# A change to a kernel

A Trainium2 kernel in raw Bass. Each change is traced through the code before it is run; then its result is given, and at the end why.

## The inputs

From the reference program:

~~~python
D_MODEL = 1024
BATCH = 1
SEQ = 256
DEPTH = 2
N_A_LAYERS = max(1, DEPTH // 2)
N_B_LAYERS = DEPTH - N_A_LAYERS
DIFF_HEADS = 8
DIFF_QK_DIM = 64
DIFF_V_DIM = 2 * DIFF_QK_DIM
T5_BUCKETS = 32
T5_MAX_DISTANCE = 128
MLA_HEADS = 16
MLA_QK_NOPE = 128
MLA_QK_ROPE = 64
MLA_V_DIM = 128
MLA_Q_LORA = 512
MLA_KV_LORA = 256
ROPE_BASE = 10000.0
D_FF = 2816
CONV_WIDTH = 3
PLE_DIM = 256
Q_BLOCK = 128
RMS_EPS = 1e-6
NEG_INF = -1e30
POS_OFFSET_MAX = 1024
GRID_W = 64
CTX_LEN = 256
N_MIXERS = 2
HEAD_DIM = 64
NORM_EPS = 1e-6
ATTN_SCALE = HEAD_DIM ** -0.5
A_HEADS = 16
A_KV_HEADS = 4
A_GROUP = A_HEADS // A_KV_HEADS
A_WIDTH = A_HEADS * HEAD_DIM
A_KV_WIDTH = A_KV_HEADS * HEAD_DIM
A_IN = 2 * A_WIDTH + 2 * A_KV_WIDTH
ROPE_THETA = 10000.0
ROPE_AXIS_DIM = HEAD_DIM // 2
ROPE_HALF = ROPE_AXIS_DIM // 2
B_HEADS = 16
B_WIDTH = B_HEADS * HEAD_DIM
B_IN = 4 * B_WIDTH
WIN_R = 8
WIN_C = 16
N_A_LAYERS_2 = (DEPTH + N_MIXERS - 1) // N_MIXERS
N_B_LAYERS_2 = DEPTH // N_MIXERS
def setup_inputs(seed=0):
    out = dict(first_inputs(seed))
    for name, value in second_inputs(seed + 1).items():
        if name != "x":
            out[name + "_2"] = value
    return out
def setup_inputs(seed=0):
    import zlib
    import numpy as np
    out = dict(_drawn_inputs(seed))
    spreads = {}
    factors = {'a_lam_k1': 8.0,
     'a_lam_q2': 8.0,
     'kv_norm': 4.726,
     'ckv_norm': 4.801,
     'k_nope_norm': 8.0,
     'k_pe_norm': 8.0,
     'b_cq_norm': 8.0,
     'b_q_nope_norm': 8.0,
     'b_q_pe_norm': 8.0,
     'ffn_conv_b': 3.682,
     'ple_norm': 6.194,
     'ctx_2': 4.431,
     'norm_g_2': 8.0,
     'b_mod_2': 8.0,
     'a_q_norm_g_2': 8.0,
     'a_k_norm_g_2': 8.0,
     'b_rpb_2': 64.0,
     'final_norm_g_2': 7.911}
    for name, (base, spread) in spreads.items():
        noise = np.random.default_rng([zlib.crc32(name.encode()), seed]).standard_normal(out[name].shape)
        drawn = base * np.exp(spread * noise) if base else spread * noise
        out[name] = __import__('jax').numpy.asarray(drawn.astype(out[name].dtype))
    for name, factor in factors.items():
        out[name] = (out[name] * factor).astype(out[name].dtype)
    return out
~~~

## The kernel

This version passes the check below. Parts that the changes do not touch are left out, as marked.

~~~python
import math
from contextlib import ExitStack
import numpy as np
import concourse.bass as bass
from concourse import mybir
F32 = mybir.dt.float32
F32R = mybir.dt.float32r
BF16 = mybir.dt.bfloat16
I32 = mybir.dt.int32
ACT = mybir.ActivationFunctionType
ALU = mybir.AluOpType
AX = mybir.AxisListType.X
P = 128
T = 256
D = 1024
KD = D // P
FF = 2816
FT = FF // P
PT = 8
PW = PT * P
RAWS = 6
SPL = 3
EPS = 1e-6
NEG = -1e30
LAM_INIT = 0.8 - 0.6 * math.exp(0.0)
STEPS = 31
G32 = 32
# ... lines 28 to 34 stand in the diff
for _name, _m in STREAM:
    START[_name] = _n
    _n += _m
# ... lines 38 to 44 stand in the diff
for _name, _m in UNITS:
    U0[_name] = _n
    _n += _m
VCOLS = [("attn0", 8), ("attn1", 8), ("kvn", 8), ("ffn0", 8), ("ffn1", 8), ("ple0", 8), ("ple1", 8),
         ("aq", 1), ("ak", 1), ("sub", 1), ("lamv", 4), ("ckv", 2), ("knope", 1), ("kpe", 1), ("cq", 4), ("qnope", 1),
         ("qpe", 1), ("cw0_0", 44), ("cw1_0", 44), ("cw2_0", 44), ("cb_0", 44),
         ("cw0_1", 44), ("cw1_1", 44), ("cw2_1", 44), ("cb_1", 44),
         ("c", 8), ("cc", 8), ("ng0", 8), ("ng1", 8), ("bm0", 24), ("bm1", 24), ("a2q", 1), ("a2k", 1), ("fin", 8),
         ("invf", 1)]
VC = {}
# ... lines 55 to 61 left out
CC = {}
# ... lines 63 to 67 left out
TOKEN = ([("dq", 0, 8, 4), ("ckv", 0, 8, 3)] + [("uqp", g, 4, 2) for g in range(2)] + [("uqn", g, 4, 2) for g in range(4)]
# ... lines 69 to 71 left out
for _name, _g, _k, _m in TOKEN:
    _p += _m
    TEND.append(_p)
    TBLK.append(_b)
    TVAL.append(_v)
    if _name == "ukv":
        _v += 2
# ... lines 79 to 84 stand in the diff
AU0, AJ0 = {}, {}
_u = _j = 0
for _s in ("l0", "l1", "a", "b"):
    AU0[_s], AJ0[_s] = _u, _j
    _u += AT_UNITS[_s]
# ... lines 90 to 103 left out
def program(nc, wst, vec, cst, x_t, ctx_t, p_t, pos, pos4, tab, rpb, lam4, grow, y_t):
    with ExitStack() as ctx:
        def sb(name, shape, dt=F32):
            return ctx.enter_context(nc.sbuf_tensor(name, shape, dt))
        def sem(name):
            return ctx.enter_context(nc.semaphore(name))
        RAW = sb("RAW", [P, RAWS, PW])
        WH = sb("WH", [P, SPL, PW], F32R)
        WL = sb("WL", [P, SPL, PW], F32R)
# ... lines 113 to 115 left out
        M = sb("M", [P, 14336])
        B = sb("B", [P, 8192])
        V = sb("V", [P, NV])
        C = sb("C", [P, NC])
        ATP = sb("ATP", [P, 2, 512])
# ... lines 121 to 125 left out
        RCOL = sb("RCOL", [P, 2])
        CS = sb("CS", [P, 2, T])
        SM = sb("SM", [P, 104])
# ... lines 129 to 133 left out
        mv = M[:, :]
# ... lines 135 to 161 left out
        PG = ATP[:, :, :]
# ... lines 163 to 167 left out
        Q2 = mv[:, 0:4096].rearrange("p (n t) -> p n t", t=512)
        K2 = mv[:, 4096:8192].rearrange("p (n t) -> p n t", t=512)
        V2 = mv[:, 8192:12288].rearrange("p (n c) -> p n c", n=4)
        Z2 = B[:, 0:4096].rearrange("p (n t) -> p n t", t=512)
        QB = mv[:, 0:2048].rearrange("p (n t) -> p n t", t=T)
        ZB = mv[:, 2048:4096].rearrange("p (n t) -> p n t", t=T)
        NB = B[:, :].rearrange("p (a h k) -> p a h k", a=2, h=16)
# ... lines 175 to 180 stand in the diff
        ROT = C[:, CC["rot"]:CC["rot"] + P]
        ROT2 = C[:, CC["rot2"]:CC["rot2"] + P]
        CAUSAL = C[:, CC["causal"]:CC["causal"] + P]
        NBM = C[:, CC["nbm"]:CC["nbm"] + 64]
        SEL = C[0:4, CC["sel"]:CC["sel"] + 2]
        COS2 = C[:, CC["cos2"]:CC["cos2"] + T]
        SIN2 = C[:, CC["sin2"]:CC["sin2"] + T]
        EPSC = SM[:, 0:1]
        LAM = SM[:, 1:2]
        SUBG = SM[:, 2:3]
        XT_OUT = mv[:, 0:2048].rearrange("p (n t) -> p n t", t=T)
        def col(name, i=0):
            return V[:, VC[name] + i:VC[name] + i + 1]
        PRB = [ATP[:, :, :], RSQ[:, :, :], HSQ[:, :, :]]
        TMP = [HRS[:, 0, 0:T], HRS[:, 1, 0:T]]
        QG = {"l0": SM[:, 8:9], "l1n": SM[:, 9:10], "l1p": SM[:, 10:11], "a": SM[:, 11:12]}
# ... lines 197 to 211 left out
        def token_sum(b, n):
            return SM[:, 56 + 8 * (b % 2):56 + 8 * (b % 2) + n]
        def token_scale(b, n):
            return SM[:, 16 + 8 * (b % 2):16 + 8 * (b % 2) + n]
# ... lines 216 to 219 left out
        G = [ctx.enter_context(nc.psum_tensor(f"G{i}", [P, 512], F32)) for i in range(2)]
        AA = ctx.enter_context(nc.psum_tensor("A", [P, 2048], F32))
        RO = ctx.enter_context(nc.psum_tensor("R", [P, 1024], F32))
        A = [AA[:, 512 * i:512 * i + 512] for i in range(4)]
        R, O = RO[:, 0:512], RO[:, 512:1024]
        ST = [R, O]
        w_raw = [sem(f"w_raw{i}") for i in range(RAWS)]
        w_hi, w_lo, w_used = sem("w_hi"), sem("w_lo"), sem("w_used")
        bank_free = [sem("bank_free0"), sem("bank_free1")]
# ... lines 229 to 233 left out
        tm_mm, tm_sq, tm_ss, tm_rt, tm_rc, tm_ap, tm_tr, tm_ev, tm_xl, tm_v, in_row = (
            sem("tm_mm"), sem("tm_sq"), sem("tm_ss"), sem("tm_rt"), sem("tm_rc"), sem("tm_ap"), sem("tm_tr"),
            sem("tm_ev"), sem("tm_xl"), sem("tm_v"), sem("in_row"))
        row_sq, row_mm, row_rt, row_ok = sem("row_sq"), sem("row_mm"), sem("row_rt"), sem("row_ok")
        row_tr, row_col = sem("row_tr"), sem("row_col")
        hn_sq, hn_mm, hn_rt, hn_rc, hn_ok = (sem("hn_sq"), sem("hn_mm"), sem("hn_rt"),
                                                    sem("hn_rc"), sem("hn_ok"))
        rp_mm, rp_a, rp_b, rp_ok = sem("rp_mm"), sem("rp_a"), sem("rp_b"), sem("rp_ok")
# ... lines 242 to 258 left out
        XS = {}
        n = 0
        for name, m in (("l0", 8), ("l0_o", 8), ("ffn0", 8), ("pg0", 8), ("l1", 16),
                        ("ffn1", 8), ("pg1", 8), ("a", 16), ("b", 16)):
            n += m
            XS[name] = n
        RSW = {}
        n = k = 0
        for name, m in (("l0", 4), ("ffn0", 4), ("pg0", 4), ("l1", 4), ("ffn1", 4), ("pg1", 4),
                        ("a", 4), ("ac", 4), ("b", 4), ("bc", 4), ("fin", 4)):
# ... lines 269 to 276 stand in the diff
        block = ctx.enter_context(nc.Block())
        @block.sync
        def _(sp):
            sp.dma_start(V[:, :], vec).then_inc(in_vec, 16)
            def panel(p, slot, freed):
                if freed is not None:
# ... lines 283 to 302 left out
        def _(pe):
            mm = nc.tensor.matmul
            def take(p):
                pe.wait_ge(w_hi, p + 1)
                pe.wait_ge(w_lo, p + 1)
            def mm3(out, lh, ll, rh, rl, start, stop):
                mm(out, lh, rh, start=start, stop=False, skip_group_check=True)
                mm(out, lh, rl, start=False, stop=False, skip_group_check=True)
                return mm(out, ll, rh, start=False, stop=stop, skip_group_check=True)
            def wtile(slot, i, n=1):
                return WH[:, slot, i * P:(i + n) * P], WL[:, slot, i * P:(i + n) * P]
            def bank(u):
                if u >= 2:
                    pe.wait_ge(bank_free[u % 2], u // 2)
                return G[u % 2]
            def x_come(fresh, k, kt, per=1):
                if fresh is not None:
                    pe.wait_ge(x_hi, fresh - per * (kt - 1 - k))
                    pe.wait_ge(x_lo, fresh - per * (kt - 1 - k))
            def gemm_unit(u, p, first, kt, x, ncol, width=T, xh=XH, xl=XL, fresh=None, per=1):
                out = bank(u)
                i = first
                for c in range(ncol):
                    for k in range(kt):
# ... lines 327 to 330 left out
                        wh, wl = wtile((p + i // PT) % SPL, i % PT)
# ... lines 332 to 336 left out
            def value_unit(u, p, tts):
                nb = len(tts) // 2
                outs = [bank(u + b) for b in range(nb)]
                for k in range(KD):
                    if k % 4 == 0:
                        take(p + k // 4)
                    wh, wl = wtile((p + k // 4) % SPL, 2 * (k % 4), 2)
                    for n, tt in enumerate(tts):
                        if nb == 1:
                            xh, xl = XH[:, k, tt * P:(tt + 1) * P], XL[:, k, tt * P:(tt + 1) * P]
                        else:
                            xh, xl = X2H[:, k, tt * P:(tt + 1) * P], X2L[:, k, tt * P:(tt + 1) * P]
                        m = mm3(outs[n // 2][:, (n % 2) * T:(n % 2 + 1) * T], xh, xl, wh, wl,
                                k == 0 and n % 2 == 0, k == KD - 1)
                    if k % 4 == 3:
                        m.then_inc(w_used, 1)
# ... lines 353 to 365 left out
            def col_stats(name):
                n0, m, _ = RSW[name]
                for i in range(m):
                    pe.wait_ge(row_sq, n0 + i + 1)
                    for j in range(2):
                        for tt in range(2):
                            k = mm(R[:, 2 * tt:2 * tt + 2], RSQ[:, (n0 + i) % 2, j * T + tt * P:j * T + tt * P + P],
                                   ONES[:, 0:2], start=(i == 0 and j == 0 and tt == 0), stop=(i == m - 1 and j == 1),
                                   skip_group_check=True)
                    k.then_inc(row_mm, 1)
            def token_unit(u, x, width, per, fresh=None, midway=None):
# ... lines 377 to 382 left out
                for k in range(kt):
# ... lines 384 to 387 left out
                    wh, wl = (w[:, p % SPL, (k % per) * width:(k % per + 1) * width] for w in (WH, WL))
# ... lines 389 to 407 left out
            def head_stat(c, ones):
                pe.wait_ge(hn_sq, c + 1)
                if c >= 2:
                    pe.wait_ge(hn_rt, c - 1)
                mm(ST[c % 2][:, :], ones, HSQ[:, c % 2, :], start=True, stop=True,
                   skip_group_check=True).then_inc(hn_mm, 1)
            def rotate(r, rot, src, banks=A):
                if r >= 2:
                    pe.wait_ge(rp_a, r - 1)
                mm(banks[r % 2][:, 0:T], rot, src, start=True, stop=True, skip_group_check=True).then_inc(rp_mm, 1)
            def attention(s, scores, value):
                units = attn_units(s)
                width = 1 if s == "l0" else 2
# ... lines 421 to 444 left out
            def distances(c):
# ... lines 446 to 450 left out
                for j in range(16):
                    for i in range(3):
                        mm(near[:, 16 * j:16 * j + 16], STEP[c][:, j * T:j * T + P],
                           TABB[:, i, 0:2, :].rearrange("p g h -> p (g h)"), start=(i == 0), stop=(i == 2),
                           skip_group_check=True)
                    for i in range(3):
                        m = mm(far[:, 32 * j:32 * j + 32], STEP[c][:, j * T + P:(j + 1) * T],
                               TABB[:, i, :, :].rearrange("p g h -> p (g h)"), start=(i == 0), stop=(i == 2),
                               skip_group_check=True)
# ... lines 460 to 505 left out
            def ffn(layer):
# ... lines 507 to 509 left out
                def hidden(par, pslot, bslot, free, p, fresh=None):
                    pe.wait_ge(bank_free[bslot], free)
                    for c in range(2):
                        take(p + c)
                        for k in range(KD):
                            if c == 0:
                                x_come(fresh, k, KD)
                            wh, wl = wtile((pslot + c) % SPL, k)
# ... lines 518 to 520 left out
                def down(par, pslot, ready, p, first, last):
                    take(p)
                    pe.wait_ge(f_h, ready)
                    for c in range(KD):
                        wh, wl = wtile(pslot % SPL, c)
# ... lines 526 to 556 left out
            for u, (name, g, kt, panels) in enumerate(TOKEN):
# ... lines 558 to 570 left out
                if 4 <= u <= 8:
                    for r in range(2 * u - 8, min(2 * u - 6, 9)):
                        pe.wait_ge(tm_ev, 4 if r == 0 else 6 + 2 * ((r - 1) // 4))
                        rotate(r, ROT, KP if r == 0 else QP[:, r - 1, :], ST)
            def scores_l1(out, unit):
                p, qt, nk, *_ = unit
                for c in range(2):
                    mm(out[c][:, 0:nk * P], QT[:, 2 * p + c, qt * P:(qt + 1) * P], KN[:, 2 * p + c, 0:nk * P],
                       start=True, stop=False, skip_group_check=True)
                for c in range(2):
                    m = mm(out[c][:, 0:nk * P], QP[64 * c:64 * c + 64, p, qt * P:(qt + 1) * P],
                           KP[64 * c:64 * c + 64, 0:nk * P], start=False, stop=True, skip_group_check=True)
                return m
            def value_l1(out, pt, unit):
                p = unit[0]
                for c in range(2):
                    for k in range(2):
                        hd = 2 * p + c
                        m = mm(out[:, c * T + k * P:(c + 1) * T], VA[:, k, hd * P:(hd + 1) * P], pt[:, c, k, k * P:T],
                               start=(c == 0 and k == 0), stop=(k == 1), skip_group_check=True)
                return m
            pe.wait_ge(tm_ev, TBLOCKS)
            pe.wait_ge(tm_v, TVALS)
            pe.wait_ge(rp_ok, RP["a_k"])
            attention("l1", scores_l1, value_l1)
            pe.wait_ge(at_g, AJ0["a"])
            for u in range(4):
                gemm_unit(U0["l1_o"] + u, START["l1_o"] + 4 * u, 0, 16, 0, 2)
            ffn(1)
            ple(1)
            def modulation(layer):
                def turned(tiles, rows):
# ... lines 603 to 605 left out
                    for t in tiles:
                        m = mm(O[:, 2 * t:2 * t + 2], YS[:, t * P:(t + 1) * P], SEL, start=True, stop=True,
                               skip_group_check=True)
# ... lines 609 to 611 left out
                for g in range(3):
# ... lines 613 to 615 left out
                    for k in range(KD):
# ... lines 617 to 620 left out
                        for w in (WH, WL):
                            for half in range(2):
                                m = mm(y[half][0:4, :], CCH[:, k, :], w[:, p % SPL, 512 * half:512 * half + 512],
                                       start=(k == 0 and w is WH), stop=(k == KD - 1 and w is WL),
                                       skip_group_check=True)
                        m.then_inc(w_used, 1)
                turned(range(2 * KD, 3 * KD), 6 * layer + 6).then_inc(m_mm, 1)
            def gemm_wide(tag, n, fresh=None):
                for u in range(n):
                    gemm_unit(U0[tag] + u, START[tag] + u, 0, KD, 0, 1, 512, X2H, X2L, fresh if u == 0 else None, 2)
                    yield u
# ... lines 632 to 651 stand in the diff
                for c in range(2):
                    m = mm(out[c][:, 0:nk * P], Q2[64 * c:64 * c + 64, t, qt * P:(qt + 1) * P],
                           K2[64 * c:64 * c + 64, t // 4, k0:512], start=True, stop=True, skip_group_check=True)
                return m
            def value_a(out, pt, unit):
                t, qt, nk, *_ = unit
                for k in range(nk):
                    for c in range(2):
                        kv = 2 * (t // 4) + c
# ... lines 661 to 668 stand in the diff
            pe.wait_ge(at_o, AT_JOBS["a"])
            for u in gemm_wide("a_o", 8):
                pass
            row_stats("b")
            row_stats("bc", O)
            modulation(1)
            for u in gemm_wide("b_k", 8, XS["b"]):
                pass
            for u in range(4):
                out = U0["b_q"] + u
                gemm_unit(out, START["b_q"] + 2 * u, 0, KD, 0, 2, T, X2H[:, :, 0:T], X2L[:, :, 0:T])
            for g in range(4):
                value_unit(U0["b_v"] + 2 * g, START["b_v"] + 2 * g, (0, 1, 2, 3))
# ... lines 682 to 705 left out
        def _(dv):
# ... lines 707 to 717 left out
            def ahead(p):
                while nxt[0] < min(p + SPL, NPAN):
                    split_lo(nxt[0], nxt[0] % SPL, nxt[0] % RAWS)
                    nxt[0] += 1
            def used(p):
                dv.wait_ge(w_used, p)
            def row_factor(name, buf):
                i = RSW[name][2]
                dv.wait_ge(row_rt, i + 1)
                v.reciprocal(RST[:, buf, :], RST[:, buf, :]).then_inc(row_ok, 1)
                dv.wait_ge(row_ok, i + 1)
            xn = [0]
            def x_rest(src, gain, xb, n):
                for k in range(n):
                    xn[0] += 1
                    dv.wait_ge(x_hi, xn[0])
                    v.scalar_tensor_tensor(XL[:, xb + k, :], src[:, k, :], col(gain, k),
                                           XH[:, xb + k, :].bitcast(F32), ALU.mult, ALU.subtract).then_inc(x_lo, 1)
            def two(u):
                return G[u % 2][:, :].rearrange("p (a t) -> p a t", a=2)
            def evac(u, end, dst, buf):
                used(end)
                v.tensor_tensor(dst, two(u), bc(RST[:, buf, :], 2), ALU.mult).then_inc(bank_free[u % 2], 1)
            def evac_plain(u, end, dst):
                used(end)
                v.tensor_copy(dst, G[u % 2][:, :]).then_inc(bank_free[u % 2], 1)
            def head_apply(c, dst, gain, w=512):
                dv.wait_ge(hn_rt, c + 1)
# ... lines 746 to 756 stand in the diff
                for n in range(len(units) + 4):
                    if n < len(units):
                        a = AU0[s] + n
                        sc = lanes(a, units[n][2])
                        dv.wait_ge(at_s, a + 1)
                        b = bias(sc, units[n])
                        if b is not None:
# ... lines 764 to 766 left out
                        v.tensor_reduce(small(80, a, 2), sc, AX, ALU.max, negate=True).then_inc(at_mx, 1)
                    if 1 <= n <= len(units):
# ... lines 769 to 772 left out
                        v.reciprocal(rc, sm).then_inc(at_rc, 1)
                        dv.wait_ge(at_rc, a + 1)
                        if s == "l0":
                            p0, p1 = PRB[a % 3][:, 0, 0:nk * P], PRB[a % 3][:, 1, 0:nk * P]
                            v.tensor_scalar(p1, p1, rc[:, 1:2], LAM, ALU.mult, ALU.mult).then_inc(at_lm, 1)
                            dv.wait_ge(at_lm, a + 1)
                            v.scalar_tensor_tensor(p0, p0, rc[:, 0:1], p1, ALU.mult, ALU.add).then_inc(at_p, 1)
# ... lines 780 to 791 left out
            v.memset(EPSC, EPS).then_inc(small_ok, 1)
# ... lines 793 to 963 left out
            for u, (name, g, kt, panels) in enumerate(TOKEN):
                outs = [G[0][:, :], G[1][:, :]] if u % 2 == 0 else A[0:2]
                if u == 0:
                    ahead(START["l1_dq"] + 1)
                    dv.wait_ge(row_rt, RSW["l1"][2] + 1)
                    v.reciprocal(RCOL[:, :], RCOL[:, :]).then_inc(row_ok, 1)
# ... lines 970 to 978 left out
                heads = {"dq": 1, "ckv": 2, "uqp": 8}.get(name, 4)
                if u >= 2:
                    for tt in range(2):
                        b = TBLK[u] + tt
                        dv.wait_ge(tm_sq, b + 1)
                        v.tensor_reduce(token_sum(b, heads), SQB[:, tt, :].rearrange("p (h d) -> p h d", h=heads), AX,
                                        ALU.add).then_inc(tm_ss, 1)
                if u == 2:
                    token_rest(1)
                for tt in range(2):
                    b = TBLK[u] + tt
                    sc = token_scale(b, heads)
                    dv.wait_ge(tm_rt, b + 1)
                    v.reciprocal(sc, sc).then_inc(tm_rc, 1)
                    dv.wait_ge(tm_rc, b + 1)
                    if b >= 2:
                        dv.wait_ge(tm_tr, b - 1)
                    if u < 2:
                        link(v.tensor_scalar(sc, sc, RCOL[:, tt:tt + 1], None, ALU.mult))
                    if name == "dq":
                        v.scalar_tensor_tensor(TOK[:, tt, :], outs[tt], sc, GROW[:, 0:512], ALU.mult,
                                               ALU.mult).then_inc(tm_ap, 1)
                    elif name == "ckv":
                        link(v.scalar_tensor_tensor(TOK[:, tt, 0:256], outs[tt][:, 0:256], sc[:, 0:1], GROW[:, 512:768],
                                                    ALU.mult, ALU.mult))
                        v.tensor_scalar(TOK[:, tt, 256:384].rearrange("p (a c) -> p a c", a=2), bc(outs[tt][:, 256:320], 2),
                                        sc[:, 1:2], None, ALU.mult).then_inc(tm_ap, 1)
                    else:
                        v.tensor_tensor(TOK[:, tt, :].rearrange("p (h d) -> p h d", h=heads),
                                        outs[tt].rearrange("p (h d) -> p h d", h=heads),
                                        sc.unsqueeze(2).broadcast_to([P, heads, 512 // heads]), ALU.mult).then_inc(tm_ap, 1)
                if 4 <= u <= 8:
# ... lines 1011 to 1017 stand in the diff
                return v.tensor_tensor(d, d, bc(CAUSAL, 2), ALU.add)
            def out_l1(un, o, j):
                dv.wait_ge(at_oh, un[0] + 1)
                v.tensor_tensor(flat2(XL, un[0]), o[:, :], flat2(XH, un[0]).bitcast(F32), ALU.subtract).then_inc(at_g, 1)
# ... lines 1022 to 1036 left out
            def normed(a, b):
                for name, src, buf in ((a, H, 0), (b, CX, 1)):
                    row_factor(name, buf)
                    for q in range(4):
                        v.tensor_tensor(XT[:, 2 * q:2 * q + 2, buf * T:(buf + 1) * T], src[:, 2 * q:2 * q + 2, :],
                                        bc(RST[:, buf, :], 2), ALU.mult).then_inc(x_norm, 1)
            def modulated(layer):
                dv.wait_ge(x_norm, 8 * layer + 8)
                for i in range(17):
                    if i < 16:
                        k, r = i // 2, i % 2
                        xt = XT[:, k, r * T:(r + 1) * T]
                        v.tensor_scalar(xt, xt, GS[:, r, k:k + 1], MD[:, r, k:k + 1], ALU.mult,
                                        ALU.add).then_inc(x_full, 1)
                    if i:
                        k, r = (i - 1) // 2, (i - 1) % 2
                        xn[0] += 1
                        dv.wait_ge(x_hi, xn[0])
                        v.tensor_tensor(X2L[:, k, r * T:(r + 1) * T], XT[:, k, r * T:(r + 1) * T],
                                        X2H[:, k, r * T:(r + 1) * T].bitcast(F32), ALU.subtract).then_inc(x_lo, 1)
# ... lines 1057 to 1081 stand in the diff
                t, r = un[0], un[1] // 2
                gated(o, Z2[:, t, r * T:(r + 1) * T], j)
            def gated(o, z, j):
                n = j - AJ0["a"]
                if n >= 2:
                    dv.wait_ge(at_o, n - 1)
                v.tensor_tensor(TMP[n % 2], o[:, 0:T], z, ALU.mult).then_inc(at_g, 1)
            attention("a", no_bias, out_a)
            for u in range(8):
                e = START["a_o"] + u + 1
# ... lines 1092 to 1094 left out
                v.scalar_tensor_tensor(H[:, u, :], g[:, 0:T], MD[:, 0, 16 + u:17 + u], H[:, u, :], ALU.mult,
                                       ALU.add).then_inc(h_upd, 1)
                v.scalar_tensor_tensor(CX[:, u, :], g[:, T:512], MD[:, 1, 16 + u:17 + u], CX[:, u, :], ALU.mult,
                                       ALU.add).then_inc(bank_free[(U0["a_o"] + u) % 2], 1)
# ... lines 1099 to 1109 left out
            for u in range(4):
# ... lines 1111 to 1113 left out
                v.tensor_scalar(QB[:, 2 * u:2 * u + 2, :], two(U0["b_q"] + u), 0.125, None,
                                ALU.mult).then_inc(bank_free[(U0["b_q"] + u) % 2], 1)
# ... lines 1116 to 1139 left out
        def _(ac):
# ... lines 1141 to 1147 left out
            def ahead(p):
                while nxt[0] < min(p + SPL, NPAN):
                    n = nxt[0]
                    split_hi(n, n % SPL, n % RAWS, 16 * (n // RAWS + 1))
                    nxt[0] += 1
# ... lines 1153 to 1161 left out
            def head_square(c, src, w=512):
                if c >= 2:
                    ac.wait_ge(hn_mm, c - 1)
                act(HSQ[:, c % 2, 0:w], src, ACT.Square).then_inc(hn_sq, 1)
            def head_root(c, dim, w=512):
                ac.wait_ge(hn_mm, c + 1)
                if c >= 2:
                    ac.wait_ge(hn_ok, c - 1)
                act(HRS[:, c % 2, 0:w], ST[c % 2][:, 0:w], ACT.Sqrt, bias=EPSC, scale=1.0 / dim).then_inc(hn_rt, 1)
            def attention(s, out=None):
                units = attn_units(s)
                width = 1 if s == "l0" else 2
                for n in range(len(units) + 4):
# ... lines 1175 to 1185 left out
                    if n < len(units):
                        nk = units[n][2]
                        a = AU0[s] + n
                        sc = lanes(a, nk)
# ... lines 1190 to 1253 left out
            for u in range(4):
# ... lines 1255 to 1261 left out
                for tt in range(2):
                    act(V0[:, tt, u * T:(u + 1) * T], G[g % 2][:, tt * T:(tt + 1) * T], ACT.Copy,
                        scale=RCOL[:, tt:tt + 1]).then_inc(v_ok if tt == 0 else bank_free[g % 2], 1)
# ... lines 1265 to 1285 left out
            def ffn(layer, ready, free):
# ... lines 1287 to 1292 left out
                def conv(b, bslot, freed, j, n):
# ... lines 1294 to 1296 left out
                    for a in range(2):
                        act(CB[b][:, a, :], U[b][:, a, 2:2 + T], ACT.Identity,
                            bias=V[:, bass.ds(j + VC[f"cb_{layer}"] + FT * a, 1)],
                            scale=V[:, bass.ds(j + VC[f"cw2_{layer}"] + FT * a, 1)]).then_inc(f_c, 1)
# ... lines 1301 to 1347 left out
            def token_out(u):
                name, g, kt, panels = TOKEN[u]
                for tt in range(2):
                    ac.wait_ge(tm_tr, TBLK[u] + tt + 1)
                    src = A[2 + tt].rearrange("p (k t) -> p k t", k=4)
# ... lines 1353 to 1365 left out
            def token_root(u, tt, heads):
# ... lines 1367 to 1371 left out
                if TOKEN[u][0] == "ckv":
                    act(token_scale(b, 2)[:, 0:1], token_sum(b, 2)[:, 0:1], ACT.Sqrt, bias=EPSC, scale=1.0 / 256)
                    act(token_scale(b, 2)[:, 1:2], token_sum(b, 2)[:, 1:2], ACT.Sqrt, bias=EPSC,
                        scale=1.0 / 64).then_inc(tm_rt, 1)
                else:
                    act(token_scale(b, heads), token_sum(b, heads), ACT.Sqrt, bias=EPSC,
                        scale=1.0 / TDIM[TOKEN[u][0]]).then_inc(tm_rt, 1)
            for u, (name, g, kt, panels) in enumerate(TOKEN):
# ... lines 1380 to 1390 left out
                heads = {"dq": 1, "ckv": 2, "uqp": 8}.get(name, 4)
                for tt in range(2):
# ... lines 1393 to 1396 left out
                    if name == "ukv":
                        act(VA[:, tt, g * 512:(g + 1) * 512], outs[tt], ACT.Copy).then_inc(tm_v, 1)
                        continue
                    b = TBLK[u] + tt
                    if u >= 3:
                        ac.wait_ge(tm_ss, b - 5)
                    if name == "dq":
                        act(SQB[:, tt, :], outs[tt], ACT.Square, scale=RCOL[:, tt:tt + 1],
                            accum_out=token_sum(b, 1)).then_inc(tm_sq, 1)
                    elif name == "ckv":
                        act(SQB[:, tt, 0:256], outs[tt][:, 0:256], ACT.Square, scale=RCOL[:, tt:tt + 1],
                            accum_out=token_sum(b, 2)[:, 0:1])
                        act(SQB[:, tt, 256:320], outs[tt][:, 256:320], ACT.Square, scale=RCOL[:, tt:tt + 1],
                            accum_out=token_sum(b, 2)[:, 1:2]).then_inc(tm_sq, 1)
                    else:
                        act(SQB[:, tt, :], outs[tt], ACT.Square).then_inc(tm_sq, 1)
# ... lines 1413 to 1418 left out
            def out_l1(un, o):
                act(flat2(XH, un[0]), o[:, :], ACT.Copy).then_inc(at_oh, 1)
# ... lines 1421 to 1426 left out
            act(CCH[:, :, 0:2], SILC, ACT.Copy).then_inc(m_hi, 1)
            def modulated(layer, a, b):
                root(a, 0, D)
                root(b, 1, D, O)
                for g in range(3):
                    for k in range(KD):
                        ahead(START[f"mod{layer}"] + KD * g + k + 1)
                    ac.wait_ge(w_used, START[f"mod{layer}"] + KD * (g + 1))
                    for half in range(2):
                        y = A[half] if g != 1 else A[2 + half]
                        n = g * D + 512 * half
                        act(YS[:, n:n + 512], y[0:4, :], ACT.Copy).then_inc(m_y, 1)
                for k in range(KD):
                    for r in range(2):
# ... lines 1441 to 1470 stand in the diff
            modulated(1, "b", "bc")
            for u in range(8):
                ahead(START["b_k"] + u + 1)
            for u in range(4):
                ahead(START["b_q"] + 2 * u + 2)
            for g in range(4):
                e = START["b_v"] + 2 * g + 2
                ahead(e)
                ac.wait_ge(w_used, e)
                for b in range(2):
                    u = U0["b_v"] + 2 * g + b
                    act(V2[:, 2 * b:2 * b + 2, g * T:(g + 1) * T], G[u % 2][:, :].rearrange("p (a c) -> p a c", a=2),
                        ACT.Copy).then_inc(bank_free[u % 2], 1)
            for u in range(4):
                e = START["b_z"] + 2 * u + 2
                ahead(e)
                ac.wait_ge(w_used, e)
                act(flat2(ZB, u), G[(U0["b_z"] + u) % 2][:, :], ACT.Silu).then_inc(bank_free[(U0["b_z"] + u) % 2], 1)
# ... lines 1489 to 1493 left out
        def _(gp):
            g = nc.gpsimd
            def squares(name, src, ready):
                n0, m, _ = RSW[name]
                for i in range(m):
# ... lines 1499 to 1502 left out
                    g.tensor_tensor(RSQ[:, n % 2, :], flat2(src, i), flat2(src, i), ALU.mult).then_inc(row_sq, 1)
# ... lines 1504 to 1529 left out
            def rope(r, dst, cos):
                gp.wait_ge(rp_mm, r + 1)
                g.tensor_tensor(dst, dst, cos, ALU.mult).then_inc(rp_b, 1)
                gp.wait_ge(rp_b, r + 1)
                gp.wait_ge(rp_a, r + 1)
                g.tensor_tensor(dst, dst, ATP[:, r % 2, 0:T], ALU.add).then_inc(rp_ok, 1)
            def ffn(layer):
                hb, p0 = FT * layer, START[f"ffn{layer}"]
                def hidden(b, n, free):
                    if free is not None:
                        gp.wait_ge(w_used, free)
                    gp.wait_ge(f_sg, n + 1)
                    gp.wait_ge(f_a, n + 1)
                    g.tensor_tensor(HID[b], CB[b][:, 0, :], SG[b], ALU.mult).then_inc(f_hid, 1)
                    g.tensor_tensor(HH[:, b, :], CB[b][:, 0, :], SG[b], ALU.mult).then_inc(f_hh, 1)
# ... lines 1545 to 1552 left out
            def ple(layer):
                for u in range(4):
                    gp.wait_ge(p_sg, 4 * layer + u + 1)
                    evacuated(gp, U0[f"pp{layer}"] + u)
                    g.tensor_tensor(PG[:, u % 2, :], PG[:, u % 2, :], flat2(PJ, u), ALU.mult).then_inc(p_m, 1)
            gp.dma_start(GROW, grow.broadcast_to([P, 768])).then_inc(in_row, 16)
# ... lines 1559 to 1564 left out
            rope(RP["l1_kpe"], KP, CS[:, 0, :])
            for c in range(8):
                rope(RP["l1_uqp"] + c, QP[:, c, :], CS[:, 0, :])
            squares("ffn1", H, after("l1_o"))
            ffn(1)
            squares("pg1", H, updated(8))
            gp.wait_ge(at_g, AJ0["a"])
            gp.dma_start(CX, ctx_t).then_inc(in_cx, 16)
            ple(1)
            squares("a", H, updated(12))
# ... lines 1575 to 1581 stand in the diff
                             rpb[:, :, 64 * (3 - r):64 * (7 - r)]).then_inc(in_nb, 16)
            squares("b", H, updated(16, 2))
            squares("bc", CX, lambda i: (evacuated(gp, U0["a_o"] + 2 * i), evacuated(gp, U0["a_o"] + 2 * i + 1)))
            gated("b", lambda n: (XH[:, n, :], XL[:, n, :]))
            squares("fin", H, lambda i: (gp.wait_ge(h_upd, 24 + i + 1), evacuated(gp, U0["b_o"] + i)))
def _tiles(w):
    k, c = w.shape
    return w.reshape(k // P, P, c // P, P).transpose(2, 0, 1, 3).reshape(-1, P, P)
def _value_tiles(w, per):
    k, c = w.shape
    return w.reshape(k // P, P, c // P // per, per, P).transpose(2, 0, 3, 1, 4).reshape(-1, P, P)
# ... lines 1593 to 1649 left out
def kernel(**inputs):
# ... lines 1651 to 1657 left out
    w_a = a["a_w_in_2"][0]
    order = [h for t in range(8) for h in ((t, t + 4) if t < 4 else (t + 4, t + 8))]
    perm = np.concatenate([np.arange(64 * h, 64 * h + 64) for h in order])
    w_b = a["b_w_in_2"][0]
    qkv = a["a_w_qkv"][0]
    parts = {
        "l0_q": _tiles(qkv[:, :1024]), "l0_k": _tiles(qkv[:, 1024:2048]), "l0_v": _value_tiles(qkv[:, 2048:], 2),
        "l0_o": _tiles(a["a_w_o"][0]),
        "l1_dq": _value_tiles(a["b_w_dq"][0], 4), "l1_ckv": _wide_tiles(dkv, 3),
        "l1_uqp": _value_tiles(uq[:, :, 128:].reshape(512, 1024), 4),
        "l1_uqn": _value_tiles(uq[:, :, :128].reshape(512, 2048), 4),
# ... lines 1669 to 1675 stand in the diff
    }
    for i in range(2):
        parts[f"ffn{i}"] = _ffn_tiles(a["ffn_w_in"][i], a["ffn_w_out"][i])
        parts[f"pp{i}"] = _tiles(a["ple_w_proj"][i])
        parts[f"pg{i}"] = _tiles(a["ple_w_gate"][i])
        parts[f"mod{i}"] = _value_tiles(a["w_mod_2"][i], 8)
# ... lines 1682 to 1727 left out
~~~

## The check

Each version is built for the chip and then run in the instruction-level simulator with its race detector on. The run must end, and the outputs must be finite and agree with the reference within bounds. A version can fail by a data race, a semaphore race, a deadlock, NaN or inf, wrong values, a read of memory that it has not written, or a refusal by the build. The simulator fills memory that was never written with NaN and refuses most reads of bytes that still belong to an earlier tile.

## Change 1, to the kernel above

~~~diff
--- before.py
+++ after.py
@@ -28,7 +28,7 @@
 STREAM = [("l0_q", 8), ("l0_k", 8), ("l0_v", 8), ("l0_o", 8), ("ffn0", 66), ("pp0", 2), ("pg0", 8),
           ("l1_dq", 4), ("l1_ckv", 3), ("l1_uqp", 4), ("l1_uqn", 8), ("l1_kv", 8),
           ("l1_o", 16), ("ffn1", 66), ("pp1", 2), ("pg1", 8),
-          ("mod0", 24), ("a_k", 2), ("a_q", 8), ("a_v", 2), ("a_z", 8), ("a_o", 8),
+          ("mod0", 24), ("a_q", 8), ("a_kv", 4), ("a_z", 8), ("a_o", 8),
           ("mod1", 24), ("b_k", 8), ("b_q", 8), ("b_v", 8), ("b_z", 8), ("b_o", 8)]
 START = {}
 _n = 0
@@ -38,7 +38,7 @@
 NPAN = _n
 UNITS = [("l0_q", 4), ("l0_k", 4), ("l0_v", 4), ("l0_o", 4), ("ffn0", 22), ("pp0", 4), ("pg0", 4),
          ("l1_o", 4), ("ffn1", 22), ("pp1", 4), ("pg1", 4),
-         ("a_k", 2), ("a_q", 8), ("a_v", 2), ("a_z", 8), ("a_o", 8),
+         ("a_z", 8), ("a_o", 8),
          ("b_k", 8), ("b_q", 4), ("b_v", 8), ("b_z", 4), ("b_o", 4)]
 U0 = {}
 _n = 0
@@ -79,6 +79,7 @@
     else:
         _b += 2
 TBLOCKS, TVALS = _b, _v
+WIDE = [("q", 0, START["a_q"] + 4), ("q", 1, START["a_q"] + 8), ("kv", 0, START["a_kv"] + 4)]
 TDIM = {"dq": 512, "uqp": 64, "uqn": 128, "ukn": 128}
 AT_UNITS = {"l0": 16, "l1": 16, "a": 32, "b": 16}
 AT_JOBS = {"l0": 8, "l1": 8, "a": 16, "b": 8}
@@ -175,6 +176,8 @@
         X2H = XH[:, :, :].rearrange("p (n a) t -> p n (a t)", a=2)
         X2L = XL[:, :, :].rearrange("p (n a) t -> p n (a t)", a=2)
         XT = Q2
+        SQA = mv[:, 7168:8192].rearrange("p (t c) -> p t c", t=2)
+        TOKA = mv[:, 5120:7168].rearrange("p (t c) -> p t c", t=4)
         IDT = C[:, CC["ident"]:CC["ident"] + P]
         ONES = C[:, CC["ones"]:CC["ones"] + P]
         BLK = C[:, CC["blk"]:CC["blk"] + P]
@@ -269,8 +272,8 @@
             RSW[name] = (n, m, k)
             n += m
             k += 1
-        HN = {"l0_q": 0, "l0_k": 4, "l0_o": 8, "a_k": 12, "a_q": 14}
-        RP = {"l1_kpe": 0, "l1_uqp": 1, "a_k": 9, "a_q": 11}
+        HN = {"l0_q": 0, "l0_k": 4, "l0_o": 8}
+        RP = {"l1_kpe": 0, "l1_uqp": 1, "a_q": 9, "a_k": 17}
         w_ap = wst
         def evacuated(eng, u):
             eng.wait_ge(bank_free[u % 2], u // 2 + 1)
@@ -632,20 +635,54 @@
             row_stats("a")
             row_stats("ac", O)
             modulation(0)
-            for u in gemm_wide("a_k", 2, XS["a"]):
-                if u:
-                    head_stat(HN["a_k"], BLK)
-            for u in gemm_wide("a_q", 8):
-                head_stat(HN["a_k"] + u + 1, BLK)
-                pe.wait_ge(hn_ok, HN["a_k"] + u + 1)
-                rotate(RP["a_k"] + u, ROT2, K2[:, u, 0:T] if u < 2 else Q2[:, u - 2, 0:T])
-            value_unit(U0["a_v"], START["a_v"], (0, 1, 2, 3))
-            head_stat(HN["a_q"] + 7, BLK)
-            for j in range(6, 8):
-                pe.wait_ge(hn_ok, HN["a_q"] + j + 1)
-                rotate(RP["a_q"] + j, ROT2, Q2[:, j, 0:T])
+            sets = [A, [G[0][:, :], G[1][:, :], R, O], A]
+            def wide_unit(u, fresh, at4, at6):
+                name, g, end = WIDE[u]
+                for k in range(KD):
+                    p = end - 4 + k // 2
+                    if k % 2 == 0:
+                        take(p)
+                    x_come(fresh, k, KD, 2)
+                    wh, wl = (w[:, p % SPL, (k % 2) * 512:(k % 2 + 1) * 512] for w in (WH, WL))
+                    for tt in range(4):
+                        m = mm3(sets[u][tt], X2H[:, k, tt * P:(tt + 1) * P], X2L[:, k, tt * P:(tt + 1) * P], wh, wl,
+                                k == 0, k == KD - 1)
+                        if k == KD - 1 and tt < 3:
+                            m.then_inc(tm_mm, 1)
+                    if k % 2:
+                        m.then_inc(w_used, 1)
+                    if k == 3 and at4 is not None:
+                        at4()
+                    if k == 5 and at6 is not None:
+                        at6()
+            def wide_turn(u):
+                n = 2 if WIDE[u][0] == "kv" else 4
+                for tt in range(4):
+                    pe.wait_ge(tm_ap, TBLOCKS + 4 * u + tt + 1)
+                    if n == 2:
+                        pe.wait_ge(tm_v, TVALS + tt + 1)
+                    for i in range(n):
+                        m = nc.tensor.transpose(sets[u][tt][:, i * P:(i + 1) * P], TOKA[:, tt, i * P:(i + 1) * P], IDT)
+                    m.then_inc(tm_tr, 1)
+            def wide_rotate(u, banks):
+                pe.wait_ge(tm_ev, TBLOCKS + 4 * u + 2)
+                for i, bank_of in enumerate(banks):
+                    src = Q2[:, 4 * u + i, 0:T] if u < 2 else K2[:, i, 0:T]
+                    mm(bank_of[:, 0:T], ROT2, src, start=True, stop=True, skip_group_check=True).then_inc(rp_mm, 1)
+            wide_unit(0, XS["a"], None, None)
+            evacuated(pe, U0["pg1"] + 2)
+            evacuated(pe, U0["pg1"] + 3)
+            wide_unit(1, None, lambda: wide_turn(0), lambda: wide_rotate(0, sets[0]))
+            pe.wait_ge(tm_ev, TBLOCKS + 4)
+            pe.wait_ge(rp_a, RP["a_q"] + 4)
+            wide_unit(2, None, lambda: wide_turn(1), lambda: wide_rotate(1, sets[1]))
+            pe.wait_ge(tm_ev, TBLOCKS + 8)
+            pe.wait_ge(rp_a, RP["a_q"] + 8)
             for u in gemm_wide("a_z", 8):
-                pass
+                if u == 1:
+                    wide_turn(2)
+                elif u == 3:
+                    wide_rotate(2, ST)
             def scores_a(out, unit):
                 t, qt, nk, *_ = unit
                 k0 = 0 if nk == 4 else T
@@ -661,8 +698,8 @@
                         m = mm(out[64 * c:64 * c + 64, 0:T], V2[:, k + (0 if nk == 4 else 2), kv * 64:(kv + 1) * 64],
                                pt[:, c, k, :], start=(k == 0), stop=(k == nk - 1), skip_group_check=True)
                 return m
-            pe.wait_ge(hn_ok, HN["a_q"] + 8)
-            pe.wait_ge(rp_ok, RP["a_q"] + 8)
+            pe.wait_ge(tm_ev, TBLOCKS + 12)
+            pe.wait_ge(rp_ok, RP["a_k"] + 2)
             evacuated(pe, U0["a_z"] + 6)
             evacuated(pe, U0["a_z"] + 7)
             attention("a", scores_a, value_a)
@@ -746,11 +783,11 @@
                 v.reciprocal(HRS[:, c % 2, 0:w], HRS[:, c % 2, 0:w]).then_inc(hn_rc, 1)
                 dv.wait_ge(hn_rc, c + 1)
                 v.scalar_tensor_tensor(dst, dst, gain, HRS[:, c % 2, 0:w], ALU.mult, ALU.mult).then_inc(hn_ok, 1)
-            def rope(r, sin, banks=A):
+            def rope(r, sin, src):
                 dv.wait_ge(rp_mm, r + 1)
                 if r >= 2:
                     dv.wait_ge(rp_ok, r - 1)
-                v.tensor_tensor(ATP[:, r % 2, 0:T], banks[r % 2][:, 0:T], sin, ALU.mult).then_inc(rp_a, 1)
+                v.tensor_tensor(ATP[:, r % 2, 0:T], src[:, 0:T], sin, ALU.mult).then_inc(rp_a, 1)
             biased = [0]
             def attention(s, bias, take_out=None):
                 units = attn_units(s)
@@ -1011,7 +1048,7 @@
                     if u == 4:
                         dv.wait_ge(r_sin, 2)
                     for r in range(2 * u - 8, min(2 * u - 6, 9)):
-                        rope(r, CS[:, 1, :], ST)
+                        rope(r, CS[:, 1, :], ST[r % 2])
                 ahead(TEND[u])
             def bias_l1(sc, un):
                 d = sc[:, :, un[1] * P:(un[1] + 1) * P]
@@ -1057,25 +1094,44 @@
             normed("a", "ac")
             modulation(0)
             modulated(0)
-            for u in range(2):
-                e = START["a_k"] + u + 1
-                ahead(e)
-                evac_plain(U0["a_k"] + u, e, K2[:, u, :])
+            sets = [A, [G[0][:, :], G[1][:, :], R, O], A]
+            def wide_rope(u):
+                banks = ST if u == 2 else sets[u]
+                for i in range(len(banks)):
+                    rope(RP["a_q"] + 4 * u + i, SIN2, banks[i])
+            for u, (name, g, end) in enumerate(WIDE):
+                ahead(end - 1)
                 if u:
-                    head_apply(HN["a_k"], K2[:, 0, :], col("a2k"))
-            for u in range(8):
-                e = START["a_q"] + u + 1
-                ahead(e)
-                evac_plain(U0["a_q"] + u, e, Q2[:, u, :])
-                if u == 0:
-                    head_apply(HN["a_k"] + 1, K2[:, 1, :], col("a2k"))
-                else:
-                    head_apply(HN["a_q"] + u - 1, Q2[:, u - 1, :], QG["a"])
-                rope(RP["a_k"] + u, SIN2)
-            ahead(START["a_v"] + 2)
-            head_apply(HN["a_q"] + 7, Q2[:, 7, :], QG["a"])
-            for j in range(6, 8):
-                rope(RP["a_q"] + j, SIN2)
+                    wide_rope(u - 1)
+                heads, width = (4, 256) if name == "kv" else (8, 512)
+                def summed(tt):
+                    b = 4 * u + tt
+                    dv.wait_ge(tm_sq, TBLOCKS + b + 1)
+                    v.tensor_reduce(token_sum(b, heads), SQA[:, b % 2, 0:width].rearrange("p (h d) -> p h d", h=heads), AX,
+                                    ALU.add).then_inc(tm_ss, 1)
+                def applied(tt):
+                    b = 4 * u + tt
+                    sc = token_scale(b, heads)
+                    dv.wait_ge(tm_rt, TBLOCKS + b + 1)
+                    v.reciprocal(sc, sc).then_inc(tm_rc, 1)
+                    dv.wait_ge(tm_rc, TBLOCKS + b + 1)
+                    if u:
+                        dv.wait_ge(tm_tr, TBLOCKS + b - 3)
+                    v.tensor_tensor(TOKA[:, tt, 0:width].rearrange("p (h d) -> p h d", h=heads),
+                                    sets[u][tt][:, 0:width].rearrange("p (h d) -> p h d", h=heads),
+                                    sc.unsqueeze(2).broadcast_to([P, heads, 64]), ALU.mult).then_inc(tm_ap, 1)
+                summed(0)
+                summed(1)
+                applied(0)
+                summed(2)
+                applied(1)
+                summed(3)
+                applied(2)
+                applied(3)
+                ahead(end)
+            for u in range(4):
+                ahead(START["a_z"] + u + 1)
+            wide_rope(2)
             for u in range(8):
                 ahead(START["a_z"] + u + 1)
             def out_a(un, o, j):
@@ -1441,30 +1497,56 @@
                         ac.wait_ge(x_full, 16 * layer + 2 * k + r + 1)
                         act(X2H[:, k, r * T:(r + 1) * T], XT[:, k, r * T:(r + 1) * T], ACT.Copy).then_inc(x_hi, 1)
             modulated(0, "a", "ac")
-            for u in range(2):
-                ahead(START["a_k"] + u + 1)
+            sets = [A, [G[0][:, :], G[1][:, :], R, O], A]
+            def wide_out(u):
+                for tt in range(4):
+                    ac.wait_ge(tm_tr, TBLOCKS + 4 * u + tt + 1)
+                    t = slice(tt * P, (tt + 1) * P)
+                    if u < 2:
+                        i = act(Q2[:, 4 * u:4 * u + 4, t], sets[u][tt].rearrange("p (k t) -> p k t", k=4), ACT.Copy,
+                                scale=QG["a"])
+                    else:
+                        i = act(K2[:, 0:2, t], sets[u][tt][:, 0:256].rearrange("p (k t) -> p k t", k=2), ACT.Copy,
+                                scale=col("a2k"))
+                    i.then_inc(tm_ev, 1)
+            for u, (name, g, end) in enumerate(WIDE):
+                ahead(end - 2)
                 if u:
-                    head_root(HN["a_k"], 64)
-                evacuated(ac, U0["a_k"] + u)
-                head_square(HN["a_k"] + u, K2[:, u, :])
-            for u in range(8):
-                ahead(START["a_q"] + u + 1)
-                head_root(HN["a_k"] + u + 1, 64)
-                evacuated(ac, U0["a_q"] + u)
-                head_square(HN["a_q"] + u, Q2[:, u, :])
-            e = START["a_v"] + 2
-            ahead(e)
-            ac.wait_ge(w_used, e)
-            for b in range(2):
-                u = U0["a_v"] + b
-                act(V2[:, 2 * b:2 * b + 2, 0:T], G[u % 2][:, :].rearrange("p (a c) -> p a c", a=2),
-                    ACT.Copy).then_inc(bank_free[u % 2], 1)
-            head_root(HN["a_q"] + 7, 64)
+                    wide_out(u - 1)
+                ahead(end - 1)
+                heads, width = (4, 256) if name == "kv" else (8, 512)
+                def squared(tt):
+                    b = 4 * u + tt
+                    if tt < 3:
+                        ac.wait_ge(tm_mm, len(TOKEN) + 3 * u + tt + 1)
+                    else:
+                        ac.wait_ge(w_used, end)
+                    if b >= 2:
+                        ac.wait_ge(tm_ss, TBLOCKS - 4 + b - 1)
+                    act(SQA[:, b % 2, 0:width], sets[u][tt][:, 0:width], ACT.Square).then_inc(tm_sq, 1)
+                def rooted(tt):
+                    b = 4 * u + tt
+                    ac.wait_ge(tm_ss, TBLOCKS - 4 + b + 1)
+                    act(token_scale(b, heads), token_sum(b, heads), ACT.Sqrt, bias=EPSC, scale=1.0 / 64).then_inc(tm_rt, 1)
+                squared(0)
+                squared(1)
+                rooted(0)
+                squared(2)
+                rooted(1)
+                squared(3)
+                rooted(2)
+                rooted(3)
+                if name == "kv":
+                    for tt in range(4):
+                        act(V2[:, tt, 0:T], sets[u][tt][:, 256:512], ACT.Copy).then_inc(tm_v, 1)
+                ahead(end)
             for u in range(8):
                 e = START["a_z"] + u + 1
                 ahead(e)
                 ac.wait_ge(w_used, e)
                 act(Z2[:, u, :], G[(U0["a_z"] + u) % 2][:, :], ACT.Silu).then_inc(bank_free[(U0["a_z"] + u) % 2], 1)
+                if u == 1:
+                    wide_out(2)
             attention("a")
             for u in range(8):
                 ahead(START["a_o"] + u + 1)
@@ -1575,7 +1657,7 @@
             gp.wait_ge(in_cx, 16)
             squares("ac", CX, always)
             for u in range(10):
-                rope(RP["a_k"] + u, K2[:, u, 0:T] if u < 2 else Q2[:, u - 2, 0:T], COS2)
+                rope(RP["a_q"] + u, Q2[:, u, 0:T] if u < 8 else K2[:, u - 8, 0:T], COS2)
             gated("a", lambda n: (X2H[:, n // 2, T * (n % 2):T * (n % 2) + T], X2L[:, n // 2, T * (n % 2):T * (n % 2) + T]))
             for r in range(4):
                 gp.dma_start(NB[64 * (r % 2):64 * (r % 2) + 64, r // 2, :, :],
@@ -1669,7 +1751,7 @@
         "l1_kv": np.stack([_value_tiles(ukv[:, :, 128 * i:128 * i + 128].reshape(256, 2048), 4).reshape(4, PT, P, P)
                            for i in range(2)], 1).reshape(-1, P, P),
         "l1_o": _tiles(a["b_w_o"][0]),
-        "a_q": _tiles(w_a[:, :1024][:, perm]), "a_k": _tiles(w_a[:, 1024:1280]), "a_v": _value_tiles(w_a[:, 1280:1536], 2),
+        "a_q": _value_tiles(w_a[:, :1024][:, perm], 4), "a_kv": _value_tiles(w_a[:, 1024:1536], 4),
         "a_z": _tiles(w_a[:, 1536:][:, perm]), "a_o": _tiles(a["a_w_out_2"][0][perm]),
         "b_q": _tiles(w_b[:, :1024]), "b_k": _tiles(w_b[:, 1024:2048]), "b_v": _value_tiles(w_b[:, 2048:3072], 2),
         "b_z": _tiles(w_b[:, 3072:]), "b_o": _tiles(a["b_w_out_2"][0]),
~~~

### Trace

1. Hunks in order.
 - STREAM/UNITS: a_k (2), a_q (8), a_v (2) become a_q (8), a_kv (4), 12 panels either way; the units leave G's numbering.
 - WIDE: three passes of 4 panels.
 - SQA = mv 7168:8192, TOKA = mv 5120:7168; both lie in the K2 region 4096:8192.
 - HN loses a_k/a_q; RP becomes a_q 9, a_k 17.
 - PE: wide_unit, wide_turn, wide_rotate over banks A, G+R+O, A.
 - DVE: rope takes a bank; summed/applied loops. ACT: squared, rooted, wide_out, V2 writes. Pool: rope order. Host: tile layouts.

2. Unit numbering. Old a_k..a_v made 12 units, an even count, so a_z parity holds: U0["a_z"] is now where a_k was. Counts up to pg1: 4+4+4+4+22+4+4+4+22+4+4 = 80, so a_z starts at 80, G0. Bank waits: `bank(u)` waits bank_free[0] >= 40 for u=80, met by pg1's evacuation. The wide units do not increment bank_free, consistent with removed units. But G0/G1 reuse between wide unit 1 and a_z 0 needs another order: PE waits `tm_ev, TBLOCKS+8` and `rp_a, RP["a_q"]+8` before gemm_wide. These cover transposes evacuated and rotations read by DVE. Closed.

3. Buffer overlap. K2 tile n occupies 4096+512n; tiles 0,1 are 4096:5120. TOKA 5120:7168 is 4×512, SQA 7168:8192 is 2×512. V2 begins at 8192. XT = Q2 = 0:4096. Z2 is in B. K2 has only two used tiles in layer a (`t // 4` is 0 or 1). No overlap inside. The views of the older users of mv 4096:8192 stand in lines left out; SQA's first write follows tm_mm behind modulated(0). Q2 overwriting XT: wide_out(0) writes Q2 tiles 0..3 after tm_tr, when unit 0's matmuls have run (tm_ap chain). XT readers are ACT x_hi copies and DVE x_lo subtracts for all k; unit 0's last k waits x_lo at full XS["a"], so all are done. Closed.

4. x_come indices: fresh − 2(7−k): with 16 increments, k=0 waits first 2. Both r halves per k are in. Right.

5. PE tm_mm counts. ACT waits `len(TOKEN) + 3*u + tt + 1` for tt<3, and w_used >= end for tt=3. Each wide unit gives three tm_mm. The TOKEN units' own tm_mm count is in left-out lines (377-407); one per unit is implied by len(TOKEN), with the second half seen via w_used. The last matmul, tt=3, k=7 carries w_used: k odd gives increments at k=1,3,5,7, four per unit. At k=7, tt=3 m gets w_used only; one increment each. Good. w_used value `end` = START+4 counts all panels up to it, if every panel gives one increment.

6. PSUM start flags in wide_unit. Each tt has its own bank, 512 wide, start at k==0. `mm3(..., k == 0, k == KD-1)` resets each bank once. Banks A before unit 0: modulation uses y = A[half] or A[2+half] read by ACT into YS (m_y), and O for turned. ACT finished reading A before x_full modulated values: DVE modulated needs MD, from turned, which waits on YS presumably. Unit 0 waits x_hi, so chained. R, O for unit 1: row stats R/O read by root(a), root(b, O), and O holds turned outputs read to make MD/GS; these precede x_full. The gate part of MD (16..23) comes from `turned(range(2*KD,3*KD), ...)`; its evacuation reader stands in left-out lines. If DVE/ACT takes it before x_full then O is safe; the earlier passing code wrote ST by head_stat after only hn_sq, so line order there is not shown. Unit 1 is much later, and DVE's in-order evacuation before modulated's applied(…) does not itself bind PE to it; however wide_unit 0 requires x_lo from DVE at its end, and `modulation(0)` on DVE precedes `modulated(0)`, in program order with semaphores; x_lo's in-order completion covers it. Pass.
   G0/G1 for unit 1: `evacuated(pe, U0["pg1"]+2)` and +3 cover the last G users. But the turn also: bank_free of pg1 units 2 and 3 = last for each parity. Closed.

7. Unit 1 with interleaved at4 = wide_turn(0) after k=3, and at6 = wide_rotate(0) after k=5. wide_turn(0) waits tm_ap >= TBLOCKS+tt+1, from DVE applied(0..3) of u=0. Does DVE/ACT need anything of PE beyond? ACT u=0: ahead(end−2), ahead(end−1) are splits for panels up to end−1−... `ahead(p)` splits through p+SPL−1. split_hi of panel n into slot n%3 needs w_used >= n−2. ahead(end−2), with end=START+4=s+4: splits panels below s+5, i.e. through s+4, which waits w_used s+2, reached at unit 0 k=3. ahead(end−1): panel s+5, w_used s+3. ahead(end) after rooted(3): panel s+6, w_used s+4. Unit 1 uses panels s+4..s+7; k=0..3 needs s+4, s+5. These are split before squared. So the PE passes k=3 and takes wide_turn(0) with s+6 split by `ahead(end)` on ACT after rooted(3); not needed before the turn. DVE: ahead(end−1) gives below s+6, so through s+5; then applied; then ahead(end). Does DVE's split of s+4 precede? Yes. k=4 needs s+6: ACT ahead(s+4) after rooted(3), w_used s+4 met. ACT u=1: `ahead(end−2)`=ahead(s+6) splits to s+8, needing w_used s+6, given at unit 1 k=3, before the turn in PE order. s+7 needs w_used s+5 (k=1). Fine. Then wide_out(0), tm_ev. PE k=4,5 uses s+6; DVE u=1 ahead(end−1=s+7): through s+9, w_used s+7 i.e. unit 1 k=5. s+7 and s+8 follow earlier in that loop. Met at k=5 before wide_rotate(0). wide_rotate waits tm_ev TBLOCKS+2, from ACT wide_out(0), reached. Then the PE does k=6 with s+7: split_hi by ACT, yes. No cycle.

8. wide_out(0) emits 4 tm_ev; rotate waits TBLOCKS+4u+2, since Q2[...,0:T] covers tt 0 and 1. Rotate u=0 writes banks sets[0][i][:,0:T], i=0..3. Are those banks free? sets[0][2] and [3] hold transposes of tt=2,3, evacuated only at tm_ev +3, +4! wide_rotate waits only +2. It writes sets[0][2][:, 0:256] and sets[0][3][:, 0:256], which ACT may still be reading in wide_out tt=2,3. Is some other wait in between? After tm_ev+2, rotations i=0, i=1 carry no waits, nor do i=2, i=3. Before wide_rotate, PE does k=4,5 mm after wide_turn with take(s+6). Does w_hi order after wide_out? take(s+6) is split before wide_out, at ahead(end) of u=0. ACT's ahead(end−1 = s+7) follows wide_out, splitting s+9. Not needed by k=5. So nothing printed orders rotate i=2 after ACT's read for tt=2.

9. Test against other semaphores: rp_mm, rp_a? Rotate lacks waits. The reading in wide_out of bank A[2] spans columns 0:512; the matmul writes columns 0:256 with start=True. ACT read of tt=2 starts right after the tm_ev +2 increment; PE can issue rotate 0,1 (fp32 256 columns, short) and then 2. Wide_out may be issued earlier than PE's reach: PE's k=4,5 take 2×4×3 matmuls of 512 columns, long compared with four ACT copies, so in timing ACT may be finished. But the order is not carried by any semaphore. A detector that works from ordering reports it irrespective of timing. The PSUM bank rule the Trainium skill gives calls for semaphore guarding by bank × quadrant.

10. A transitive order through k=4,5's waits: x_come fresh=None; take(s+6): w_hi s+7, w_lo s+7. w_hi is ACT (split_hi before wide_out(0)); w_lo is DVE split of s+6 in ahead(end) for u=0, before wide_out too. wide_turn's tm_ap waits precede. So no. Unit 2 waits tm_ev+4 later, after the rotate. Unit 1's rotate in unit 2 has the same gap: waits TBLOCKS+6, writes R and O while tt=2,3 (R, O) evacuation may be open. Unit 2's rotate uses ST with tm_ev TBLOCKS+10, and R/O are idle then; this one is sound.

11. Remaining places. token_sum/token_scale columns alternate by b%2, 8 wide: 56..71, 16..31; rooted(2) rewriting scale 0 after applied(0) has read it: rooted(2) waits tm_ss b=2 which DVE issues after applied(0) (summed(2)). Good. squared(2) waits tm_ss b−1 count: TBLOCKS−4 offset for ckv/dq. Pool rope order matches RP. DVE rope waits rp_ok r−1. TOKA rewriting waits tm_tr TBLOCKS+b−3, the earlier turn. The kv turn waits tm_v, TVALS+tt+1, since transposes overwrite the bank's zero region and share the bank with V; closed. Pool rope on Q2 0:T after rp_mm; ACT wide_out writes disjoint columns for tt 2,3.

12. Weighing: the first fault is wide_rotate(0) writing A[2] and A[3] with only `tm_ev, TBLOCKS + 4 * u + 2` against ACT's reads `sets[u][tt]` for tt=2,3. Timing usually hides it from values, but not from a detector of unordered accesses. No deadlock was found. The forecast is a data race on the PSUM bank.

Verdict before the run: it fails with a data race (chance of passing: 13 in 100).

### Result

The version deadlocked.

~~~text
DeadlockException: Deadlock detected!
simulate(): machine quiescent with 18 timeline(s) still parked — deadlock:
  core 0 I-11158: parked on SemWait { wait: SyncWait { sync_type: semaphore, id: 151, ant_name: Some("at_mx"), wait_mode: sem_ge_imm, wait_value: Some(17), wait_reg: None }, receive_overhead_ns: 4 }
  core 0 I-12664: parked on SemWait { wait: SyncWait { sync_type: semaphore, id: 109, ant_name: Some("bank_free0"), wait_mode: sem_ge_imm, wait_value: Some(24), wait_reg: None }, receive_overhead_ns: 35 }
  core 0 I-12981: parked on SemWait { wait: SyncWait { sync_type: semaphore, id: 107, ant_name: Some("w_lo"), wait_mode: sem_ge_reg, wait_value: None, wait_reg: Some("SP_tmp_70") }, receive_overhead_ns: 0 }
  core 0 I-3091: parked on SemWait { wait: SyncWait { sync_type: semaphore, id: 148, ant_name: Some("rp_ok"), wait_mode: sem_ge_imm, wait_value: Some(17), wait_reg: None }, receive_overhead_ns: 12 }
  core 0 I-8825: parked on SemWait { wait: SyncWait { sync_type: semaphore, id: 149, ant_name: Some("at_s"), wait_mode: sem_ge_imm, wait_value: Some(17), wait_reg: None }, receive_overhead_ns: 7 }
[cut]
~~~

## Trying a fix

The wait `rp_ok >= 17` is the TensorE line `pe.wait_ge(rp_ok, RP["a_k"])` before `attention("l1", ...)`. Layer 1 performs nine rotations, one for `KP` and eight for `QP`. The hunk that moved `RP["a_k"]` from 9 to 17 made this line ask for eight rotations that follow layer-1 attention. `AU0["l1"]` is 16, so `at_s >= 17` and likely `at_mx >= 17` await its first score unit. `bank_free0 >= 24` is unit 46, the first of `l1_o`. The wait needs the count 9, now `RP["a_q"]`; restoring the table would misnumber the new rotations. `RP["a_k"] + 2` later is right. Step 8's separate race is mended too: `wide_rotate` must await all four evacuations before overwriting `sets[u][2]` and `sets[u][3]`.

~~~diff
--- before.py
+++ after.py
@@ -595,5 +595,5 @@
             pe.wait_ge(tm_ev, TBLOCKS)
             pe.wait_ge(tm_v, TVALS)
-            pe.wait_ge(rp_ok, RP["a_k"])
+            pe.wait_ge(rp_ok, RP["a_q"])
             attention("l1", scores_l1, value_l1)
             pe.wait_ge(at_g, AJ0["a"])
@@ -666,5 +666,5 @@
                     m.then_inc(tm_tr, 1)
             def wide_rotate(u, banks):
-                pe.wait_ge(tm_ev, TBLOCKS + 4 * u + 2)
+                pe.wait_ge(tm_ev, TBLOCKS + 4 * u + 4)
                 for i, bank_of in enumerate(banks):
                     src = Q2[:, 4 * u + i, 0:T] if u < 2 else K2[:, i, 0:T]
~~~

Nine rotations are complete without layer-1 attention, so the first wait can end. The wider `tm_ev` wait orders every rotation after ScalarE's bank reads. It adds no cycle: all four transposes precede it, and ScalarE's earlier `ahead(end - 2)` needs only panels released by then. The remaining risk is a fault hidden by the deadlock, such as an overlap of `TOKA` or `SQA` with views in lines left out. That keeps the odds below certainty. Chance of passing: 76 in 100.

The patched version failed with a data race.

~~~text
PsumBankConflict: PSUM bank conflict (core 0): DVE READ(A) and the earlier Activation READ(A) both use PSUM bank 4, partitions 0-31, and nothing orders them: the earlier instruction is Activation instruction #793 and engine DVE is only synchronized with Activation instructions through #789. Two engines may not access one 2048-byte PSUM bank within the same 32-partition quadrant at the same time, reads included and whether or not their bytes overlap (here partitions 0-127 on Activation and 0-127 on DVE): the bank is one single-ported RAM per partition and the hardware does not arbitrate. On trn2 the NEFF runs to completion and NRT reports TRAINIUM_NC_ERROR_TYPE_PSUM_COLLISION (NRT_EXEC_COMPLETED_WITH_ERR, code 1004), a colliding read can return corrupted data and a colliding Activation or DVE write is mostly dropped; measured for every pairing of a PE write, an Activation read or write and a DVE read or write in one block, clean across quadrants and across banks. Order the two with a semaphore wait, or put them on different banks. (neuron-cc's scheduler fences such pairs, in a pass co
~~~

### A second try, on top of the first

The deadlock is gone; the race that it hid now shows. With G first, bank 4 is `A[2]`. Instruction #789 fits `rooted(2)` of the kv pass: #790 is `rooted(3)`, and #791 to #793 are the `V2` copies for `tt` 0 to 2. The DVE read is `applied(2)`, which `tm_rt` orders after `rooted(2)` only, while #793 reads `sets[2][2][:, 256:512]`. `rooted(3)` waits for `summed(3)`, issued after `applied(1)`, so `tt` 0 and 1 are ordered; 2 and 3 are not. The new kv loop set this off by reading one bank from two engines. Each copy needs `tm_ap`'s count for its `tt`, which the next transpose awaits anyway. Waiting on `tm_v` in `applied` would hold the scaling instead.

~~~diff
--- before.py
+++ after.py
@@ -1539,4 +1539,5 @@
                 if name == "kv":
                     for tt in range(4):
+                        ac.wait_ge(tm_ap, TBLOCKS + 4 * u + tt + 1)
                         act(V2[:, tt, 0:T], sets[u][tt][:, 256:512], ACT.Copy).then_inc(tm_v, 1)
                 ahead(end)
~~~

Each `V2` copy now follows VectorE's last read of its bank, for `tt` 2 and 3 alike. No cycle appears: `applied(3)` needs only `rooted(3)`, already issued, and `tm_tr` counts from `wide_turn(1)`, before the kv pass ends. `wide_turn(2)` waits for both readers. The counts match the base that `wide_turn` uses. What remains is a later fault in layer a or b, or a value error in lines left out. Chance of passing: 83 in 100.

The patched version passed the check.

The runs confirm the `rp_ok` mend and the `tm_ap` mend; the patched version was not run on a chip. The patch cures both faults. The `tm_ev` hunk ran only beside others, so no run proves its need. Its third and fourth counts are more than pass 2 needs, where the rotations go into `ST`. Given up are the overlap of the last two `V2` copies with `applied` and of the late evacuations with rotations. As the loops stand, a wait for `tm_v` in `applied` could replace the patch only for `tt` 2 and 3, which the second try does not say. For `tt` 0 and 1 it would deadlock, since the copies follow `rooted(3)`, which needs `summed(3)`, issued after `applied(1)`.

## Why change 1 failed

A wait for a count has to be met by increments that can come before it. `RP["a_k"]` served layer 1 only because `a_k` came first after the layer-1 ropes, so its base equalled their total. A chip would hang too: the code waits for a semaphore value that nothing can supply, and the debugging page of the Trainium skill names unsatisfiable waits as a cause of hangs.

The second fault falls under the Trainium skill's PSUM page: two engines that access one bank and quadrant at the same time collide, reads against reads and disjoint columns included. Before the change the values had G banks of their own, read by ScalarE alone.

The trace in hindsight. The forecast named the wrong fault. Step 1 wrote "RP becomes a_q 9, a_k 17", and step 11 wrote "Pool rope order matches RP", checking only the ropes. No step looked for other readers of the changed name, though one is printed unchanged before the layer-1 attention. Step 12 therefore missed the deadlock, and its "the first fault is wide_rotate(0)" was false.

The race in step 8 was never run alone: the failing version stops before layer a, and the first try already waited for `+ 4`. By the code it stands.

Step 11 also took the kv banks as safe because the turn waits `tm_v`. It did not compare ACT's late `V2` copies with DVE's `applied(2)` and `applied(3)`; the first try's run reported that race in bank 4, which is the bank of `tt` 2. The kv transposes write columns 0:256 of each bank; over the rest of the zero region only bits are cleared, and the values in columns 256:512 stay. So step 11's "transposes overwrite the bank's zero region" was false too. Step 6's "after only hn_sq" was also false, without bearing on the verdict: from `c` of 2 on, `head_stat` waits for `hn_rt` as well.

To carry over. When a change renumbers entries of a table of semaphore counts such as `RP`, find every use of each name, in unchanged lines too, and recount how many increments can have come by that wait. When it gives one bank and quadrant of PSUM two readers on different engines, order the reads as well.
